# A change to a kernel

A Trainium2 kernel in Tile for eight cores. Each change is traced through the code before it is run; then its result is given, and at the end why.

## The inputs

From the reference program:

~~~python
D_MODEL = 1024
BATCH = 1
SEQ = 1024
DEPTH = 1
SSM_WIDTH = D_MODEL // 4
SSM_GROUP = 16
SSM_GROUPS = SSM_WIDTH // SSM_GROUP
SSM_STATE = 64
RET_HEAD_DIM = 64
RET_WIDTH = D_MODEL // 4
RET_HEADS = RET_WIDTH // RET_HEAD_DIM
RET_CHUNK = 128
ATT_HEAD_DIM = 64
ATT_WIDTH = D_MODEL // 2
ATT_HEADS = ATT_WIDTH // ATT_HEAD_DIM
DILATED_BRANCHES = ((128, 1), (512, 4), (2048, 16))
ATT_BLOCK = 128
MIX_WIDTH = SSM_WIDTH + RET_WIDTH + ATT_WIDTH
IN_WIDTH = SSM_WIDTH + 4 * RET_WIDTH + 3 * ATT_WIDTH
D_FF = 4 * D_MODEL
DEEPNORM_ALPHA = (2 * DEPTH) ** 0.25
DEEPNORM_BETA = (8 * DEPTH) ** -0.25
LN_EPS = 1e-5
DT_MIN = 1e-3
DT_MAX = 1e-1
kernel_name = "hymba_s5_retnet_longnet_deepnorm"
_first_inputs = setup_float32
_narrow_inputs = setup_float32
~~~

The reference program's inputs, by name, type and shape, before any split over the cores:

~~~text
x: bfloat16 [1, 1024, 1024]
w_in: bfloat16 [1, 1024, 2816]
ssm_lambda_re: bfloat16 [1, 16, 64]
ssm_lambda_im: bfloat16 [1, 16, 64]
ssm_b_re: bfloat16 [1, 16, 64, 16]
ssm_b_im: bfloat16 [1, 16, 64, 16]
ssm_c_re: bfloat16 [1, 16, 16, 64]
ssm_c_im: bfloat16 [1, 16, 16, 64]
ssm_d: bfloat16 [1, 256]
ssm_log_dt: bfloat16 [1, 16]
ssm_w_glu: bfloat16 [1, 256, 256]
ssm_b_glu: bfloat16 [1, 256]
ssm_out_norm: bfloat16 [1, 256]
ret_out_norm: bfloat16 [1, 256]
attn_out_norm: bfloat16 [1, 512]
w_out: bfloat16 [1, 1024, 1024]
ln1_w: bfloat16 [1, 1024]
ln1_b: bfloat16 [1, 1024]
mlp_w1: bfloat16 [1, 1024, 4096]
mlp_w2: bfloat16 [1, 4096, 1024]
ln2_w: bfloat16 [1, 1024]
ln2_b: bfloat16 [1, 1024]
~~~

## The kernel

This version passes the check below. Parts that the changes do not touch are left out, as marked.

~~~python
import math
import ml_dtypes
import numpy as np
import concourse.bass as bass
from concourse import mybir
from concourse.replica_groups import get_cc_xor_peer_info
bf = mybir.dt.bfloat16
f32 = mybir.dt.float32
AF = mybir.ActivationFunctionType
OP = mybir.AluOpType
AX = mybir.AxisListType
GROUPS = [list(range(8))]
ALPHA = 2.0 ** 0.25
EPS = 1e-5
NEG = -1e30
NW2A = 8
TWO_PI = 2.0 * math.pi
MAGIC = 1.5 * 2.0 ** 23
def input_shard_spec():
    return {}
def _consts():
    i = np.arange(128)
# ... lines 23 to 70 left out
def kernel(tc, ins, outs):
    nc = tc.nc
    V, S, P, T = nc.vector, nc.scalar, nc.gpsimd, nc.tensor
# ... lines 74 to 79 left out
    ET = mybir.EngineType
    with ExitStack() as es:
        cp = es.enter_context(tc.sbuf_pool(name="keep", bufs=1))
        early_cm = tc.sbuf_pool(name="early", bufs=1)
        ep_ = early_cm.__enter__()
        pp = es.enter_context(tc.psum_pool(name="ps", bufs=1))
        es.enter_context(tc.manual_schedule(engines={ET.PE, ET.DVE, ET.Activation}))
        def keep(shape, dt, name):
            return cp.tile(shape, dt, name=name)
        def early(shape, dt, name, tag=None, bufs=1):
            return ep_.tile(shape, dt, tag=tag or name, bufs=bufs, name=name)
        def psum(shape, dt=f32, tag="B"):
            return pp.tile(shape, dt, tag="ps" + tag, bufs={"A": 3, "B": 2}.get(tag, 1), name="ps")
# ... lines 93 to 96 left out
        pid_s = nc.sync.partition_id()
        cb = keep([128, cb_np.shape[1]], bf, "cb")
        nc.sync.dma_start(out=cb[:, 0:128], in_=cb_d[:, 0:128])
        def C(n, a=0, b=None):
            o, w = cbo[n]
            return cb[:, o + a:o + (w if b is None else b)]
        xin = []
        def load_x(b):
            t = early([128, 2, 1024], bf, "xin", bufs=4)
            nc.sync.dma_start(out=t[:], in_=x[256 * b:256 * b + 256, :].rearrange("(b p) f -> p b f", p=128))
            xin.extend([t[:, 0, :], t[:, 1, :]])
        wz = early([128, 8, 384], bf, "wz")
        def load_wz(eng, pid, half, j):
            if j < 2:
                eng.dma_start(out=wz[:, :, 128 * j + 64:128 * j + 128], in_=w_in[:, :, bass.ds(half * 64 + 256 + 256 * j, 64)])
            eng.dma_start(out=wz[:, :, 128 * j:128 * j + 64], in_=w_in[:, :, bass.ds(pid * 64 + 1280 + 512 * j, 64)])
# ... lines 113 to 117 left out
        load_wz(nc.scalar, pid_a, pid_a // 2, 0)
        half_s = pid_s // 2
        load_wz(nc.sync, pid_s, half_s, 1)
        load_wz(nc.sync, pid_s, half_s, 2)
        load_x(2)
        load_x(3)
        nc.scalar.dma_start(out=cf[:], in_=cf_d[:, :])
        for g in range(2):
            nc.scalar.dma_start(out=ldt[64 * g:64 * g + 64, :], in_=ins["ssm_log_dt"][0:1, bass.ds(pid_a * 2 + g, 1)].to_broadcast([64, 1]))
        nc.scalar.dma_start(out=lam[:, 0:1], in_=ins["ssm_lambda_re"][0].rearrange("g n -> (g n)")[bass.ds(pid_a * 128, 128)].rearrange("(p o) -> p o", o=1))
        nc.scalar.dma_start(out=lam[:, 1:2], in_=ins["ssm_lambda_im"][0].rearrange("g n -> (g n)")[bass.ds(pid_a * 128, 128)].rearrange("(p o) -> p o", o=1))
        nc.gpsimd.dma_start(out=wz[:, :, 320:352], in_=w_in[:, :, bass.ds(pid_g * 32 + 768, 32)])
        nc.gpsimd.dma_start(out=wz[:, :, 352:384], in_=w_in[:, :, bass.ds(pid_g * 32, 32)])
        per = keep([128, 4], f32, "per")
        nc.gpsimd.dma_start(out=per[:], in_=per_d[bass.ds(pid_g, 1), :].to_broadcast([128, 4]))
        braw = early([128, 2, 16], bf, "braw")
        craw = early([32, 2, 64], bf, "craw")
        dsk = early([32, 1], bf, "dsk")
        for ri, (bn, cn) in enumerate((("ssm_b_re", "ssm_c_re"), ("ssm_b_im", "ssm_c_im"))):
            nc.gpsimd.dma_start(out=braw[:, ri, :], in_=ins[bn][0, bass.ds(pid_g * 2, 2)].rearrange("g p h -> (g p) h"))
            nc.gpsimd.dma_start(out=craw[:, ri, :], in_=ins[cn][0, bass.ds(pid_g * 2, 2)].rearrange("g h p -> (g h) p"))
        nc.gpsimd.dma_start(out=dsk[:], in_=ins["ssm_d"][0, bass.ds(pid_g * 32, 32)].rearrange("(p o) -> p o", o=1))
        def F(n, a=0, b=None):
            o, w = cfo[n]
            return cf[:, o + a:o + (w if b is None else b)]
        bbd = early([128, 2, 32], bf, "bbd")
        V.memset(bbd[:], 0.0)
        cnat = early([32, 2, 2, 64], bf, "cnat")
        nc.sync.dma_start(out=cb[:, 128:], in_=cb_d[:, 128:])
        xo = keep([128, 1024], bf, "xo")
        nc.sync.dma_start(out=xo[:], in_=x[bass.ds(pid_s * 128, 128), :])
        wrg = cp.tile([128, 8, 256], bf, tag="wrg", name="wrg")
        nc.sync.dma_start(out=wrg[:], in_=w_in[:, :, 1024:1280])
        wglu = keep([128, 2, 256], bf, "wglu")
        bglu = keep([128, 2], bf, "bglu")
        nc.sync.dma_start(out=wglu[:], in_=ins["ssm_w_glu"][0].rearrange("(q s) c -> q s c", s=2))
        nc.sync.dma_start(out=bglu[:], in_=ins["ssm_b_glu"][0].rearrange("(q s) -> q s", s=2))
        nwb = keep([128, 8], bf, "nwb")
        for nm_, a, n in (("attn_out_norm", 0, 4), ("ret_out_norm", 4, 2), ("ssm_out_norm", 6, 2)):
            nc.sync.dma_start(out=nwb[:, a:a + n], in_=ins[nm_][0].rearrange("(q s) -> q s", s=n))
        ln1 = keep([128, 2, 8], bf, "ln1")
        nc.sync.dma_start(out=ln1[:, 0, :], in_=ins["ln1_w"][0].rearrange("(k p) -> p k", p=128))
        nc.sync.dma_start(out=ln1[:, 1, :], in_=ins["ln1_b"][0].rearrange("(k p) -> p k", p=128))
        bulk = []
        def big(dst, src):
            d_ = nc.sync.dma_start(out=dst, in_=src)
            if len(bulk) >= 2:
                tc.add_manual_dep(d_.ins, bulk[-2].ins.name, mybir.DependencyInfo(mybir.DependencyClass.Sync, mybir.DependencyReason.DATA),
                                  reason="two bulk loads in flight")
            bulk.append(d_)
        wo = cp.tile([128, 8, 1024], bf, tag="wo", name="wo")
        w_out = ins["w_out"][0]
        big(wo[:, 4:6, :], w_out[256:512, :].rearrange("(q s) c -> q s c", s=2))
        big(wo[:, 6:8, :], w_out[0:256, :].rearrange("(q s) c -> q s c", s=2))
        big(wo[:, 0:4, :], w_out[512:1024, :].rearrange("(q s) c -> q s c", s=4))
        w1 = keep([128, 8, 4096], bf, "w1")
        w1d = ins["mlp_w1"][0].rearrange("(k p) c -> p k c", p=128)
        for j in range(8):
            big(w1[:, :, 512 * j:512 * j + 512], w1d[:, :, 512 * j:512 * j + 512])
        w2a = keep([128, NW2A, 1024], bf, "w2a")
        w2d = ins["mlp_w2"][0].rearrange("(f p) c -> p f c", p=128)
        for j in range(NW2A // 4):
            big(w2a[:, 4 * j:4 * j + 4, :], w2d[:, 4 * j:4 * j + 4, :])
        send = keep([128, 8, 128], bf, "send")
        sflat = send[:].rearrange("p r t -> p (r t)")
        xT = early([128, 8, 1024], bf, "xT")
        z = [early([128, 1024], bf, "z%d" % c) for c in range(3)]
        zr = early([128, 1024], bf, "zr")
        def do_x(b, on_act):
            tp = psum([128, 8, 128], bf, tag="A" if b % 2 else "B")
            for k in range(8):
                T.transpose(tp[:, k, :], xin[b][:, 128 * k:128 * k + 128], C("eye"))
            (S.copy if on_act else V.tensor_copy)(xT[:, :, 128 * b:128 * b + 128], tp[:])
        def do_z(hb, c, on_act):
            zp = psum([128, 512], tag="po%d" % (1 + c % 2) if hb else "A")
            for k in range(8):
                T.matmul(zp[:], lhsT=wz[:, k, 128 * c:128 * c + 128], rhs=xT[:, k, 512 * hb:512 * hb + 512],
                         start=k == 0, stop=k == 7)
            dst = z[c][:, 512 * hb:512 * hb + 512]
            if c == 0:
                V.tensor_scalar(dst, zp[:], F("mq"), None, OP.mult)
                S.activation(zr[:, 512 * hb:512 * hb + 512], zp[:], AF.Identity, scale=F("mr"))
            elif on_act:
                S.copy(dst, zp[:])
            else:
                V.tensor_copy(dst, zp[:])
        lamf = early([128, 2], f32, "lamf")
        dt = early([128, 1], f32, "dt")
        lt = early([128, 2], f32, "lt")
        th = early([128, 1], f32, "th")
        ang = early([128, 2, 17], f32, "ang")
        trg = early([128, 2, 17], f32, "trg")
        phi = early([128, 1], f32, "phi")
        cang = early([128, 2, 128], f32, "cang")
        rot = early([128, 3, 128], f32, "rot")
        mag = early([128, 17], f32, "mag")
        dmat = early([128, 128], bf, "dmat")
        xi = early([128, 128], bf, "xi")
        zeta = early([128, 1], f32, "zeta")
        abias = early([128, 640], bf, "abias")
        apw = early([128, 2, 17], f32, "apw")
        rho = early([128, 2, 128], f32, "rho")
        fr = early([128, 8], f32, "fr")
        bb = early([128, 2, 32], f32, "bb")
        t32 = early([128, 2, 32], f32, "t32")
        bbb = early([128, 2, 32], bf, "bbb")
        cc = early([128, 2, 32], f32, "cc")
        G = early([128, 2, 12, 32], bf, "G")
        gt = early([128, 4, 9, 32], f32, "gt")
        et = early([128, 2, 8, 32], bf, "et")
        E = early([128, 4, 128], bf, "E")
        tm = early([128, 256], bf, "tm")
        dskf = early([128, 1], f32, "dskf")
        def reduce_angle(dst, src, shape, n):
            k_ = early(shape, f32, "ang" + n)
            V.tensor_scalar(k_[:], src, 1.0 / TWO_PI, MAGIC, OP.mult, OP.add)
            V.tensor_scalar(k_[:], k_[:], MAGIC, None, OP.subtract)
            c1 = 6.28125
            c2 = float(np.float32(TWO_PI - c1))
            V.scalar_tensor_tensor(dst, k_[:], -c1, src, OP.mult, OP.add)
            V.scalar_tensor_tensor(dst, k_[:], -c2, dst, OP.mult, OP.add)
            V.tensor_scalar(dst, dst, 3.141592, -3.141592, OP.min, OP.max)
        def tables_dt():
            S.activation(dt[:], ldt[:], AF.Exp)
            V.tensor_copy(lamf[:], lam[:])
            V.tensor_scalar(lt[:], lamf[:], dt[:], None, OP.mult)
            S.activation(mag[:], F("j"), AF.Exp, scale=lt[:, 0:1])
        def tables_ret():
            S.activation(dmat[:], F("rdiff"), AF.Exp, scale=per[:, 0:1])
            S.activation(xi[:], F("xi"), AF.Exp, scale=per[:, 0:1])
            S.activation(zeta[:], F("zeta"), AF.Exp, scale=per[:, 0:1])
        def tables_angle():
# ... lines 250 to 254 left out
            S.activation(trg[:], trg[:], AF.Sin)
            yield
            V.tensor_scalar(cang[:, 0, :], F("c"), phi[:], math.pi / 2, OP.mult, OP.add)
            V.tensor_scalar(cang[:, 1, :], F("c"), phi[:], None, OP.mult)
            yield
            reduce_angle(cang[:], cang[:], [128, 2, 128], "c")
            yield
            S.activation(rot[:, 0:2, :], cang[:], AF.Sin)
        def att_tables():
            V.tensor_scalar(abias[:, 0:256], C("att", 0, 256), per[:, 1:2], None, OP.mult)
            V.tensor_scalar(abias[:, 256:512], C("att", 0, 256), per[:, 3:4], None, OP.mult)
            V.tensor_scalar(abias[:, 512:640], C("att", 256, 384), per[:, 1:2], None, OP.mult)
# ... lines 267 to 292 left out
        def tables_c():
            V.tensor_tensor(cnat[:], craw[:].unsqueeze(2).to_broadcast([32, 2, 2, 64]),
                            C("cmask")[0:32].unsqueeze(1).unsqueeze(3).to_broadcast([32, 2, 2, 64]), OP.mult)
            yield
            cps = psum([128, 2, 32], bf)
            for ri in range(2):
                T.transpose(cps[:, ri, :], cnat[:, ri].rearrange("p g n -> p (g n)"), C("eye", 0, 32)[0:32, :])
            V.tensor_copy(cc[:], cps[:])
            dps = psum([128, 2])
            T.matmul(dps[:, 0:1], lhsT=C("rep")[0:32], rhs=dsk[:], start=True, stop=True)
            V.tensor_copy(dskf[:], dps[:, 0:1])
        def tables_big():
            def bj(a, n):
                return a.unsqueeze(2).to_broadcast([128, n, 32])
            def bc(a, n):
                return a.unsqueeze(1).to_broadcast([128, n, 32])
# ... lines 309 to 325 left out
        def tables_pe():
            tps = psum([128, 256])
            for tau in range(4):
                for ri in range(2):
                    T.matmul(tps[32 * tau:32 * tau + 32, :], lhsT=bbb[:, ri, :],
                             rhs=G[:, ri, 3 - tau:11 - tau, :].rearrange("p j c -> p (j c)"),
                             start=ri == 0, stop=ri == 1, tile_position=(0, 32 * tau))
            V.tensor_copy(tm[:], tps[:])
        def tables_e():
            eps_ps = psum([128, 4, 128], bf)
            for ri in range(2):
                for h in range(2):
                    T.transpose(eps_ps[:, 2 * ri + h, :], et[:, ri, 4 * h:4 * h + 4, :].rearrange("p t c -> p (t c)"), C("eye"))
            S.copy(E[:], eps_ps[:])
# ... lines 340 to 344 left out
        def do_v1(h):
            vp = psum([128, 4, 128], bf)
            for i_ in range(4):
                n = 4 * h + i_
                T.transpose(vp[:, i_, :], zc[:, 128 * n:128 * n + 128], C("eye"))
            V.tensor_copy(v1[:, 4 * h:4 * h + 4], vp[:, :, 0:96])
        def do_v2(h):
            zc2 = zc[:].rearrange("p (n i r) -> p n r i", n=2, r=4)
            vp = psum([128, 4, 128], bf)
            for r in range(4):
                T.transpose(vp[:, r, :], zc2[:, h, r, :], C("eye"))
            S.copy(v2[:, 4 * h:4 * h + 4], vp[:, :, 0:64])
        def do_v3():
            zc3 = zc[:].rearrange("p (i r) -> p r i", r=8)
            vp = psum([128, 8, 128], bf)
            for r in range(8):
                T.transpose(vp[:, r, :], zc3[:, r, :], C("eye"))
            S.copy(v3[:], vp[:, :, 0:64])
        u = early([128, 2, 128], bf, "u")
        r1 = early([128, 2, 128], f32, "r1")
        r2 = early([128, 2, 128], f32, "r2")
        ws = early([128, 2, 128], f32, "ws")
        sp = early([128, 2, 128], bf, "sp")
        y = early([128, 256], f32, "y")
        y2 = early([128, 256], f32, "y2")
        ge = early([128, 256], bf, "ge")
        def tab(i0):
            return rot[:, i0, :].unsqueeze(1).to_broadcast([128, 2, 128])
        def ssm_u():
            up = psum([128, 2, 128])
            zu = zc[96:128, :].rearrange("p (c h t) -> p h t c", h=2, t=4)
            for tau in range(4):
                for h in range(2):
                    T.matmul(up[32 * tau:32 * tau + 32, h, :], lhsT=C("eye", 96, 128)[96:128, :], rhs=zu[:, h, tau, :],
                             start=True, stop=True, tile_position=(96, 32 * tau))
            V.tensor_copy(u[:], up[:])
        def ssm_e():
            ep = psum([128, 2, 128])
            for ri in range(2):
                for h in range(2):
                    T.matmul(ep[:, ri, :], lhsT=E[:, 2 * ri + h, :], rhs=u[:, h, :], start=h == 0, stop=h == 1)
            S.copy(ws[:], ep[:])
            P.tensor_tensor(r1[:], ws[:], tab(0), OP.mult)
            P.tensor_tensor(r2[:, 0, :], ws[:, 1, :], rot[:, 1, :], OP.mult)
            P.tensor_tensor(r2[:, 1, :], ws[:, 0, :], rot[:, 2, :], OP.mult)
            P.tensor_tensor(r1[:], r1[:], r2[:], OP.add)
        def ssm_scan():
            V.tensor_tensor_scan(ws[:].rearrange("p a b -> p (a b)"), rho[:].rearrange("p a b -> p (a b)"),
                                 r1[:].rearrange("p a b -> p (a b)"), 0.0, OP.mult, OP.add)
            P.tensor_tensor(r1[:], ws[:], tab(0), OP.mult)
            P.tensor_tensor(r2[:, 0, :], ws[:, 1, :], rot[:, 2, :], OP.mult)
            P.tensor_tensor(r2[:, 1, :], ws[:, 0, :], rot[:, 1, :], OP.mult)
            P.memset(sp[:, :, 0:1], 0.0)
            P.tensor_tensor(sp[:, :, 1:128], r1[:, :, 0:127], r2[:, :, 0:127], OP.add)
        def ssm_y():
            yp = psum([128, 2, 128])
            for h in range(2):
                T.matmul(yp[:, h, :], lhsT=tm[:, 128 * h:128 * h + 128], rhs=u[:, 0, :], start=True, stop=False)
                if h == 1:
                    T.matmul(yp[:, h, :], lhsT=tm[:, 0:128], rhs=u[:, 1, :], start=False, stop=False)
                for ri in range(2):
                    T.matmul(yp[:, h, :], lhsT=G[:, ri, 4 + 4 * h:8 + 4 * h, :].rearrange("p j c -> p (j c)"), rhs=sp[:, ri, :],
                             start=False, stop=ri == 1)
            V.scalar_tensor_tensor(y[:], u[:].rearrange("p a b -> p (a b)"), dskf[:], yp[:].rearrange("p a b -> p (a b)"), OP.mult, OP.add)
            S.activation(y2[:], y[:], AF.Square)
            V.scalar_tensor_tensor(y2[:], y2[:], 0.044715, y[:], OP.mult, OP.mult)
            V.tensor_tensor(y2[:], y2[:], y[:], OP.add)
        def ssm_out():
            S.activation(y2[:], y2[:], AF.Tanh, scale=0.7978845608028654)
            sv = sflat[96:128, :].rearrange("p (c h t) -> p h t c", h=2, t=4)
            V.scalar_tensor_tensor(ge[:], y2[:], 1.0, y[:], OP.add, OP.mult)
            for tau in range(4):
                src = ge[32 * tau:32 * tau + 32, :].rearrange("p (h c) -> p h c", h=2)
                if tau % 2:
                    S.activation(sv[:, :, tau, :], src, AF.Copy, scale=0.5)
                else:
                    V.tensor_scalar(sv[:, :, tau, :], src, 0.5, None, OP.mult)
        pass
        rqx = early([128, 8, 128], bf, "rqx", tag="wz")
        sds = []
        rsb = early([128, 8, 96], bf, "rsb")
        gtab = early([128, 32, 7], f32, "gtab")
        def ret_tables():
            P.memset(rsb[:], 0.0)
            P.memset(gtab[:], 0.0)
            P.tensor_scalar(gtab[:], gtab[:], per[:, 2:3], None, OP.add)
            P.memset(gtab[:, :, 0:1], 0.0)
        def ret_kz():
            vp = psum([128, 8, 128], bf)
            for n in range(8):
                T.transpose(vp[:, n, :], z[1][:, 128 * n:128 * n + 128], C("eye"))
            V.tensor_scalar(kz[:], vp[:], zeta[:], None, OP.mult)
            P.tensor_tensor(rqx[:], zr[:].rearrange("p (n q) -> p n q", n=8),
                            xi[:].unsqueeze(1).to_broadcast([128, 8, 128]), OP.mult)
        def ret_kv():
            kvp = psum([128, 32, 7])
            for n in range(7):
                T.matmul(kvp[:, :, n], lhsT=kz[:, n, :], rhs=v1[:, n, 64:96], start=True, stop=True)
            rst = early([128, 32, 7], f32, "rst")
            V.tensor_tensor_scan(rst[64:128].rearrange("p a b -> p (a b)"), gtab[64:128].rearrange("p a b -> p (a b)"),
                                 kvp[64:128].rearrange("p a b -> p (a b)"), 0.0, OP.mult, OP.add)
            P.tensor_copy(rsb[64:128, 1:8, 64:96], rst[64:128].rearrange("p e n -> p n e"))
        def ret_s(hb):
            if not sds:
                sds.append(early([128, 8, 128], bf, "sd", tag="xin", bufs=4))
            sd = sds[0]
            sp_ = psum([128, 4, 128])
            for n in range(4 * hb, 4 * hb + 4):
                T.matmul(sp_[:, n - 4 * hb, :], lhsT=z[1][:, 128 * n:128 * n + 128], rhs=zr[:, 128 * n:128 * n + 128],
                         start=True, stop=True)
            V.tensor_tensor(sd[:, 4 * hb:4 * hb + 4, :], sp_[:], dmat[:].unsqueeze(1).to_broadcast([128, 4, 128]), OP.mult)
        def ret_o(hb):
            op_ = psum([128, 4, 128])
            for n in range(4 * hb, 4 * hb + 4):
                T.matmul(op_[0:96, n - 4 * hb, :], lhsT=v1[:, n, :], rhs=sds[0][:, n, :], start=True, stop=n == 0)
                if n:
                    T.matmul(op_[0:96, n - 4 * hb, :], lhsT=rsb[:, n, :], rhs=rqx[:, n, :], start=False, stop=True)
            S.copy(sflat[64:96, 512 * hb:512 * hb + 512], op_[64:96].rearrange("p n q -> p (n q)"))
        def warm(n):
            wp = psum([128, 512], tag="A")
            for _ in range(n):
                T.matmul(wp[:], lhsT=C("eye"), rhs=cb[:, 0:512], start=True, stop=True)
# ... lines 467 to 501 left out
        def stat(h):
            r = slice(64 * h, 64 * h + 64)
            for si, src in enumerate((mb, lsum)):
                V.tensor_tensor(X1[:, si, 4 * h:4 * h + 4], src[:, 4 * h:4 * h + 4].unsqueeze(2).to_broadcast([128, 4, 8]),
                                C("m8").unsqueeze(1).to_broadcast([128, 4, 8]), OP.mult)
                V.tensor_tensor(X2[:, si, h], src[:, 8 + 4 * h:12 + 4 * h].unsqueeze(1).to_broadcast([128, 2, 4]),
                                C("m2").unsqueeze(2).to_broadcast([128, 2, 4]), OP.mult)
                V.tensor_copy(hs[r, si, 2], src[r, 16:24])
            yield
            hp = psum([128, 2, 2, 8])
            for i_ in range(4):
                n = 4 * h + i_
                T.matmul(hp[:, :, 0], lhsT=C("w1h", 112 - 16 * n, 240 - 16 * n), rhs=X1[:, :, n], start=i_ == 0, stop=False)
            T.matmul(hp[:, :, 1], lhsT=C("w2h", 64 - 64 * h, 192 - 64 * h), rhs=X2[:, :, h].rearrange("p s b r -> p s (b r)"),
                     start=False, stop=True)
            V.tensor_copy(hs[r, :, 0:2], hp[r])
            V.tensor_reduce(hM[r], hs[r, 0].rearrange("p b c -> p c b"), AX.X, OP.max)
            V.tensor_tensor(he[r], hs[r, 0], hM[r].unsqueeze(1).to_broadcast([64, 3, 8]), OP.subtract)
            S.activation(he[r], he[r], AF.Exp)
            yield
            V.tensor_tensor(hl[r], hs[r, 1], he[r], OP.mult)
            V.tensor_reduce(hr[r, 0], hl[r].rearrange("p b c -> p c b"), AX.X, OP.add)
            V.reciprocal(hr[r, 1], hr[r, 0])
            V.tensor_tensor(hw[r], he[r], hr[r, 1].unsqueeze(1).to_broadcast([64, 3, 8]), OP.mult)
            V.tensor_tensor(Y1[:, :, 4 * h:4 * h + 4], hw[:, 0].unsqueeze(2).to_broadcast([128, 8, 4]),
                            C("n8", 4 * h, 4 * h + 4).unsqueeze(1).to_broadcast([128, 8, 4]), OP.mult)
            V.tensor_tensor(hb2[:], hw[:, 1], C("n2", h, h + 1).to_broadcast([128, 8]), OP.mult)
            yield
            bp = psum([128, 2, 4])
            for c in range(8):
                T.matmul(bp[:, 0], lhsT=C("zh", 7 - c, 135 - c), rhs=Y1[:, c, 4 * h:4 * h + 4], start=c == 0, stop=False)
            for b in range(2):
                T.matmul(bp[:, 1], lhsT=C("zh2", 1 - b, 129 - b), rhs=hb2[:, 4 * b:4 * b + 4], start=False, stop=b == 1)
            wb = early([128, 2, 4], f32, "wb%d" % h)
            V.tensor_copy(wb[:], bp[:])
            wbs[h] = wb
        def merge_b(h):
            r = slice(64 * h, 64 * h + 64)
            wb = wbs[h]
            hs = slice(4 * h, 4 * h + 4)
            V.tensor_tensor(osc[r, 2], po[2][r], hw[r, 2].unsqueeze(2).to_broadcast([64, 8, 64]), OP.mult)
            for br in range(2):
                V.tensor_tensor(osc[:, br, hs], po[br][:, hs], wb[:, br].unsqueeze(2).to_broadcast([128, 4, 64]), OP.mult)
            yield
            mp = psum([128, 512], tag="A")
            m3 = mp[0:64, :].rearrange("p (i r) -> p r i", r=8)
            for c in range(8):
                T.matmul(m3[:, c, :], lhsT=osc[:, 2, c, :], rhs=C("eye", 64 * h, 64 * h + 64), start=c == 0, stop=False)
            for i_ in range(4):
                T.matmul(mp[0:64, 128 * i_:128 * i_ + 128], lhsT=osc[:, 0, 4 * h + i_, :], rhs=C("eye"), start=False, stop=False)
            m2 = mp[0:64, :].rearrange("p (i r) -> p r i", r=4)
            for i_ in range(4):
                T.matmul(m2[:, i_, :], lhsT=osc[:, 1, 4 * h + i_, :], rhs=C("eye"), start=False, stop=i_ == 3)
            S.copy(sflat[0:64, 512 * h:512 * h + 512], mp[0:64, :])
        def scores(gi):
            g = gl[gi]
            w = blocks[g[0]][2][1] - blocks[g[0]][2][0]
            nb = len(g)
            sps = psum([128, nb, w], tag="A")
            for i_, b in enumerate(g):
                qa, ka, (b0, b1), vs = blocks[b]
                T.matmul(sps[:, i_, :], lhsT=qa, rhs=ka, start=True, stop=False)
                T.matmul(sps[:, i_, :], lhsT=C("eye"), rhs=abias[:, b0:b1], start=False, stop=True)
            cs = slice(g[0], g[0] + nb)
            V.tensor_reduce(mb[:, cs], sps[:], AX.X, OP.max)
            V.tensor_scalar(nm[:, cs], mb[:, cs], -1.0, None, OP.mult)
            pr = early([128, nb, w], bf, "pr", bufs=3)
            for i_, b in enumerate(g):
                S.activation(pr[:, i_, :], sps[:, i_, :], AF.Exp, bias=nm[:, b:b + 1], accum_out=lsum[:, b:b + 1])
            return pr, nb * w // 128
        def ptrans(st_):
            pr, ns = st_
            ptp = psum([128, ns, 128], bf, tag="A")
            prf = pr[:].rearrange("p a (b c) -> p (a b) c", c=128)
            for s_ in range(ns):
                T.transpose(ptp[:, s_, :], prf[:, s_, :], C("eye"))
            pt = early([128, ns, 128], bf, "pt", bufs=3)
            V.tensor_copy(pt[:], ptp[:])
            return pt
        def pvmm(gi, pt):
            s_ = 0
            for b in gl[gi]:
                vs = blocks[b][3]
                for vi, va in enumerate(vs):
                    T.matmul(po[b // 8][:, b % 8, :], lhsT=pt[:, s_, :], rhs=va, start=vi == 0, stop=vi == len(vs) - 1)
                    s_ += 1
        xoT = cp.tile([128, 8, 128], bf, tag="xoT", name="xoT")
        gate = keep([128, 2, 128], f32, "gate")
        nwf = keep([128, 8], f32, "nwf")
        mh = keep([128, 4], f32, "mh")
        bgf = keep([128, 2], f32, "bgf")
        wrgv = wrg[:].rearrange("p k (q s) -> p k s q", s=2)
        def do_gate():
            tp = psum([128, 8, 128], bf)
            for k_ in range(8):
                T.transpose(tp[:, k_, :], xo[:, 128 * k_:128 * k_ + 128], C("eye"))
            S.copy(xoT[:], tp[:])
            yield
            gp = psum([128, 2, 128])
            for s in range(2):
                for k_ in range(8):
                    T.matmul(gp[:, s, :], lhsT=wrgv[:, k_, s], rhs=xoT[:, k_, :], start=k_ == 0, stop=k_ == 7)
            S.activation(gate[:], gp[:], AF.Tanh, scale=0.5)
            V.scalar_tensor_tensor(gate[:], gate[:], 1.0, gp[:], OP.add, OP.mult)
        def fold_wo(s):
            V.tensor_scalar(wo[:, s, :], wo[:, s, :], nwf[:, s:s + 1], None, OP.mult)
        def own_consts():
            P.tensor_copy(nwf[:, 0:4], nwb[:, 0:4])
            P.tensor_scalar(nwf[:, 4:8], nwb[:, 4:8], 0.5, None, OP.mult)
            P.memset(mh[:], -0.5)
            P.tensor_scalar(bgf[:], bglu[:], 0.5, None, OP.mult)
        ym = keep([128, 4, 128], bf, "ym")
        rs = keep([128, 5], f32, "rs")
        rsx = keep([128, 5, 32], bf, "rsx")
        rn = keep([128, 2], f32, "rn")
        rnx = keep([128, 128], bf, "rnx")
        own = {}
        wglv = wglu[:].rearrange("p k (q s) -> p k s q", s=2)
        def rms(dst, src, scale):
            V.tensor_scalar(dst, src, scale, EPS, OP.mult, OP.add)
            P.tensor_tensor(dst, dst, mh[:, 0:1], OP.pow)
        def own_a():
            d = own["d"] = early([128, 2, 128], f32, "d", tag="gt")
            dq = early([128, 2, 128], bf, "dq", tag="kz")
            mp = psum([128, 128])
            for s in range(2):
                T.matmul(mp[:], lhsT=C("blk"), rhs=rb[:, s, :], start=s == 0, stop=s == 1)
            V.tensor_tensor(d[:], rb[:, 0:2, :], mp[:].unsqueeze(1).to_broadcast([128, 2, 128]), OP.subtract)
            S.activation(dq[:], d[:], AF.Square)
            yield
            vp2 = psum([128, 4])
            for s in range(2):
                T.matmul(vp2[:], lhsT=dq[:, s, :], rhs=C("blk4"), start=s == 0, stop=s == 1)
            V.tensor_scalar(rs[:, 0:4], vp2[:], EPS, None, OP.add)
            P.tensor_tensor(rs[:, 0:4], rs[:, 0:4], mh[:], OP.pow)
        def own_b():
            d = own["d"]
            se = early([128, 2, 128], f32, "se", tag="xin", bufs=4)
            sqs = early([128, 2, 128], bf, "sqs", tag="et")
            sg = psum([128, 2, 128])
            for so in range(2):
                for s in range(2):
                    T.matmul(sg[:, so, :], lhsT=wglv[:, s, so], rhs=rb[:, 2 + s, :], start=s == 0, stop=s == 1)
            for s in range(2):
                S.activation(se[:, s, :], sg[:, s, :], AF.Tanh, bias=bgf[:, s:s + 1], scale=0.5)
            V.tensor_copy(rsx[:, 0:4], rs[:, 0:4].unsqueeze(2).to_broadcast([128, 4, 32]))
            yield
            rsp = psum([128, 128])
            T.matmul(rsp[:], lhsT=rsx[:, 0:4].rearrange("p a b -> p (a b)"), rhs=C("eye"), start=True, stop=True)
            V.scalar_tensor_tensor(se[:], se[:], 1.0, rb[:, 2:4, :], OP.add, OP.mult)
            S.activation(sqs[:], se[:], AF.Square)
            V.tensor_tensor(d[:], d[:], rsp[:].unsqueeze(1).to_broadcast([128, 2, 128]), OP.mult)
            for s in range(2):
                V.scalar_tensor_tensor(ym[:, s, :], d[:, s, :], nwf[:, 4 + s:5 + s], gate[:, s, :], OP.mult, OP.mult)
            yield
            rp = psum([128, 2])
            for s in range(2):
                T.matmul(rp[:, 0:1], lhsT=sqs[:, s, :], rhs=C("ones", 0, 1), start=s == 0, stop=s == 1)
            rms(rn[:, 0:1], rp[:, 0:1], 1.0 / 1024)
            V.tensor_copy(rnx[:], rn[:, 0:1].to_broadcast([128, 128]))
            yield
            rnp = psum([128, 128])
            T.matmul(rnp[:], lhsT=rnx[:], rhs=C("eye"), start=True, stop=True)
            for s in range(2):
                V.scalar_tensor_tensor(ym[:, 2 + s, :], se[:, s, :], nwf[:, 6 + s:7 + s], rnp[:], OP.mult, OP.mult)
            yield
            acc = own["acc"]
            for hf in range(2):
                cs = slice(512 * hf, 512 * hf + 512)
                hps = psum([128, 512], tag="A")
                for s in range(4):
                    T.matmul(hps[:], lhsT=ym[:, s, :], rhs=wo[:, 4 + s, cs], start=s == 0, stop=s == 3)
                V.tensor_tensor(acc[:, cs], acc[:, cs], hps[:], OP.add)
                V.bn_stats(own["st"][:, hf, :], acc[:, cs])
        SC, PT = {}, {}
        def sc(g):
            SC[g] = scores(g)
        def tr(g):
            PT[g] = ptrans(SC[g])
        def pv(g):
            pvmm(g, PT[g])
        rb = keep([128, 4, 128], bf, "rb")
        ab = keep([128, 4, 128], bf, "ab")
        ta = tables_angle()
        do_x(0, 0)
        do_x(1, 0)
        do_x(2, 0)
        do_x(3, 0)
        do_z(0, 0, 1)
        tables_dt()
        do_z(0, 1, 1)
        next(ta)
        do_z(0, 2, 1)
        do_x(4, 1)
        next(ta)
        do_x(5, 1)
        next(ta)
        next(ta, None)
        do_x(6, 0)
        do_x(7, 0)
        tables_ret()
        att_tables()
        do_v1(0)
        do_v2(0)
        def H(g):
            next(g, None)
        tc_, st0, st1, mb0, mb1 = tables_c(), stat(0), stat(1), merge_b(0), merge_b(1)
        gt_, oa, ob = do_gate(), own_a(), own_b()
        sc(0)
        sc(1)
        own_consts()
        ret_tables()
        do_z(1, 0, 0)
        tr(0)
        sc(2)
        tables_small()
        pv(0)
        do_z(1, 1, 1)
        tr(1)
        sc(3)
        pv(1)
        do_z(1, 2, 0)
        po.extend(psum([128, 8, 64], tag="po%d" % i_) for i_ in (1, 2))
        H(tc_)
        tr(2)
        do_v3()
        sc(4)
        H(tc_)
        pv(2)
        ssm_u()
        tables_big()
        tr(3)
        do_v1(1)
        sc(5)
        do_v2(1)
        pv(3)
        tr(4)
        ret_kz()
        sc(6)
        ret_s(0)
        pv(4)
        ret_kv()
        tables_e()
        tr(5)
        H(st0)
        sc(7)
        ssm_e()
        pv(5)
        H(st0)
        tr(6)
        tables_pe()
        ret_s(1)
        ssm_scan()
        sc(8)
        H(st0)
        pv(6)
        ret_o(0)
        ret_o(1)
        tr(7)
        H(st0)
        with tc.collective(replica_groups=GROUPS, shared_outs=[rb[:], ab[:]], sems=3) as ccol:
            ra, rs_, rc = ccol.sems
            def exchange(a):
                inc = ccol.remote_dma_broadcast_einops(rb[:, 2 * a:2 * a + 2], send[64 + 32 * a:96 + 32 * a], remote_sem=(ra, rs_)[a],
                                                       rearrange="R (p s) S f -> S (R p) s f", sizes={"p": 16})
                ccol.wait_inc((ra, rs_)[a], inc, acquire=[rb[:, 2 * a:2 * a + 2]])
            exchange(0)
            ssm_y()
            sc(9)
            H(gt_)
            pv(7)
            tr(8)
            ssm_out()
            exchange(1)
            H(st1)
            H(gt_)
            tr(9)
            H(st1)
            pv(8)
            warm(2)
            H(st1)
            H(mb0)
            pv(9)
            H(oa)
            H(mb0)
            H(st1)
            H(mb1)
            warm(1)
            H(oa)
            H(ob)
            H(mb1)
            inc = ccol.remote_dma_broadcast_einops(ab[:], send[0:64], remote_sem=rc, rearrange="R (p s) S f -> S (R p) s f", sizes={"p": 16})
            gate_dma = ccol.last_trigger
            ccol.wait_inc(rc, inc, acquire=[ab[:]])
            fold_wo(0)
            fold_wo(1)
            H(ob)
            fold_wo(2)
            fold_wo(3)
            warm(1)
            H(ob)
            asq = cp.tile([128, 4, 128], bf, tag="xoT", name="asq")
            S.activation(asq[:], ab[:], AF.Square)
            rp = psum([128, 2])
            for s in range(4):
                T.matmul(rp[:, 0:1], lhsT=asq[:, s, :], rhs=C("ones", 0, 1), start=s == 0, stop=s == 3)
            rms(rn[:, 1:2], rp[:, 0:1], 1.0 / 512)
            H(ob)
            st = own["st"] = keep([128, 2, 6], f32, "st")
            acc = own["acc"] = cp.tile([128, 1024], f32, tag="wrg", name="acc")
            P.tensor_scalar(acc[:], xo[:], ALPHA, None, OP.mult)
            for hf in range(2):
                cs = slice(512 * hf, 512 * hf + 512)
                hps = psum([128, 512], tag="A")
                for s in range(4):
                    T.matmul(hps[:], lhsT=ab[:, s, :], rhs=wo[:, s, cs], start=s == 0, stop=s == 3)
                V.scalar_tensor_tensor(acc[:, cs], hps[:], rn[:, 1:2], acc[:, cs], OP.mult, OP.add)
            H(ob)
        early_cm.__exit__(None, None, None)
        lp = es.enter_context(tc.sbuf_pool(name="late", bufs=1, reuse_waits="tile"))
        def late(shape, dt, name):
            return lp.tile(shape, dt, name=name)
        lnb = late([128, 4, 1024], bf, "lnb")
        w2b = late([128, 32 - NW2A, 1024], bf, "w2b")
        def behind_exchange(d_):
            tc.add_manual_dep(d_.ins, gate_dma.ins.name, mybir.DependencyInfo(mybir.DependencyClass.Sync, mybir.DependencyReason.DATA),
                              reason="weights behind the exchange")
        for j in range(NW2A // 4, 8):
            behind_exchange(nc.sync.dma_start(out=w2b[:, 4 * j - NW2A:4 * j + 4 - NW2A, :], in_=w2d[:, 4 * j:4 * j + 4, :]))
            if j == NW2A // 4:
                for q_, nm_ in enumerate(("ln1_w", "ln1_b", "ln2_w", "ln2_b")):
                    behind_exchange(nc.sync.dma_start(out=lnb[:, q_, :], in_=ins[nm_][0:1, :].to_broadcast([128, 1024])))
        acc = own["acc"]
        warm(14)
        mv = keep([128, 2], f32, "mv")
        V.bn_aggr(mv[:], st[:].rearrange("p a b -> p (a b)"))
        rsd = keep([128, 1], f32, "rsd")
        rms(rsd[:], mv[:, 1:2], 1.0)
        xn = late([128, 1024], bf, "xn")
        x1T = late([128, 8, 128], bf, "x1T")
        lnc = late([128, 2, 8], f32, "lnc")
        V.tensor_copy(lnc[:], ln1[:])
        nmr = late([128, 1], f32, "nmr")
        V.scalar_tensor_tensor(nmr[:], mv[:, 0:1], -1.0, rsd[:], OP.mult, OP.mult)
        V.tensor_scalar(xn[:, 0:512], acc[:, 0:512], mv[:, 0:1], rsd[:], OP.subtract, OP.mult)
        S.activation(xn[:, 512:1024], acc[:, 512:1024], AF.Identity, scale=rsd[:], bias=nmr[:])
        for hf in range(2):
            tp = psum([128, 4, 128], bf)
            for k_ in range(4):
                c_ = 128 * (4 * hf + k_)
                T.transpose(tp[:, k_, :], xn[:, c_:c_ + 128], C("eye"))
            for k_ in range(4):
                q_ = 4 * hf + k_
                if hf:
                    S.activation(x1T[:, q_, :], tp[:, k_, :], AF.Identity, scale=lnc[:, 0, q_:q_ + 1], bias=lnc[:, 1, q_:q_ + 1])
                else:
                    V.tensor_scalar(x1T[:, q_, :], tp[:, k_, :], lnc[:, 0, q_:q_ + 1], lnc[:, 1, q_:q_ + 1], OP.mult, OP.add)
        x1 = late([128, 1024], bf, "x1")
        P.tensor_tensor(x1[:], xn[:], lnb[:, 0, :], OP.mult)
        P.tensor_tensor(x1[:], x1[:], lnb[:, 1, :], OP.add)
        gat = cp.tile([128, 8, 1024], bf, tag="wo", name="gat")
        h1 = late([128, 32, 128], bf, "h1")
        for j in range(8):
            hps = psum([128, 4, 128], tag="A")
            order = [(i_, k_) for k_ in range(8) for i_ in range(4)] if j == 0 else [(i_, k_) for i_ in range(4) for k_ in range(8)]
            for n_, (i_, k_) in enumerate(order):
                f = 4 * j + i_
                T.matmul(hps[:, i_, :], lhsT=w1[:, k_, 128 * f:128 * f + 128], rhs=x1T[:, k_, :], start=(n_ if j == 0 else k_) == 0,
                         stop=n_ == 31 if j == 0 else k_ == 7)
            rl = lp.tile([128, 4, 128], bf, tag="rl", bufs=2, name="rl")
            S.activation(rl[:], hps[:], AF.Relu)
            V.tensor_tensor(h1[:, 4 * j:4 * j + 4, :], rl[:], rl[:], OP.mult)
            V.memset(gat[:, j, :], 0.0)
        y2s = late([128, 1024], f32, "y2s")
        st2 = late([128, 3, 6], f32, "st2")
        for q_, (c0, c1) in enumerate(((0, 512), (512, 896), (896, 1024))):
            cs = slice(c0, c1)
            hps = psum([128, c1 - c0], tag="po%d" % q_)
            for f in range(32):
                T.matmul(hps[:], lhsT=h1[:, f, :], rhs=w2a[:, f, cs] if f < NW2A else w2b[:, f - NW2A, cs], start=f == 0, stop=f == 31)
            V.scalar_tensor_tensor(y2s[:, cs], x1[:, cs], ALPHA, hps[:], OP.mult, OP.add)
            V.bn_stats(st2[:, q_, :], y2s[:, cs])
        mv2 = late([128, 2], f32, "mv2")
        V.bn_aggr(mv2[:], st2[:].rearrange("p a b -> p (a b)"))
# ... lines 886 to 888 left out
        on = late([128, 1024], bf, "on")
        parts = [slice(256 * q_, 256 * q_ + 256) for q_ in range(4)]
        for cs in parts[0:2]:
            V.scalar_tensor_tensor(y2s[:, cs], y2s[:, cs], mv2[:, 0:1], lnb[:, 2, cs], OP.subtract, OP.mult)
        V.scalar_tensor_tensor(nmr2[:], mv2[:, 0:1], -1.0, rsd2[:], OP.mult, OP.mult)
        for cs in parts[0:2]:
            V.scalar_tensor_tensor(on[:, cs], y2s[:, cs], rsd2[:], lnb[:, 3, cs], OP.mult, OP.add)
        for cs in parts[2:4]:
            S.activation(on[:, cs], y2s[:, cs], AF.Identity, scale=rsd2[:], bias=nmr2[:])
        for cs in parts[2:4]:
            V.tensor_tensor(on[:, cs], on[:, cs], lnb[:, 2, cs], OP.mult)
            V.tensor_tensor(on[:, cs], on[:, cs], lnb[:, 3, cs], OP.add)
        with tc.collective(replica_groups=GROUPS, shared_outs=[gat[:]], sems=4) as ccol:
            for arm in tc.SwitchCoreId([ET.Pool]):
                rank = arm.logical % 8
                to = get_cc_xor_peer_info(arm.logical, rank, node_id_4=arm.node_id_4)
                for q_, cs in enumerate(parts):
                    ccol.remote_dma(gat[:, rank, cs], on[:, cs], remote_sem=ccol.sems[q_], pid=to.peer_pid, routing_id=to.peer_routing_id,
                                    dma_engine_mask=to.peer_dma_mask)
                if rank == 0:
                    n_inc = sum(bin(get_cc_xor_peer_info(arm.logical ^ r, r, node_id_4=arm.node_id_4).peer_dma_mask).count("1") for r in range(8))
                    for q_, cs in enumerate(parts):
                        ccol.wait_inc(ccol.sems[q_], n_inc, acquire=[gat[:, :, cs]])
        for cs in parts:
            nc.sync.dma_start(out=out[0].rearrange("(r p) f -> p r f", r=8, p=128)[:, :, cs], in_=gat[:, :, cs])
~~~

## The check

Each version is built for the chip and then run in the instruction-level simulator with its race detector on. The run must end, and the outputs must be finite and agree with the reference within bounds. A version can fail by a data race, a semaphore race, a deadlock, NaN or inf, wrong values, a read of memory that it has not written, or a refusal by the build. The simulator fills memory that was never written with NaN and refuses most reads of bytes that still belong to an earlier tile. Tile gives a tile its slot at its first write; tiles of one tag take their slots in the order in which the code first writes them, while other ready work may be reordered; a deadlock over slots is found when the kernel is built.

## Change 1, to the kernel above

~~~diff
--- before.py
+++ after.py
@@ -167,17 +167,17 @@
             bulk.append(d_)
         wo = cp.tile([128, 8, 1024], bf, tag="wo", name="wo")
         w_out = ins["w_out"][0]
+        big(wo[:, 0:4, :], w_out[512:1024, :].rearrange("(q s) c -> q s c", s=4))
         big(wo[:, 4:6, :], w_out[256:512, :].rearrange("(q s) c -> q s c", s=2))
         big(wo[:, 6:8, :], w_out[0:256, :].rearrange("(q s) c -> q s c", s=2))
-        big(wo[:, 0:4, :], w_out[512:1024, :].rearrange("(q s) c -> q s c", s=4))
         w1 = keep([128, 8, 4096], bf, "w1")
         w1d = ins["mlp_w1"][0].rearrange("(k p) c -> p k c", p=128)
-        for j in range(8):
-            big(w1[:, :, 512 * j:512 * j + 512], w1d[:, :, 512 * j:512 * j + 512])
+        for j in range(16):
+            big(w1[:, :, 256 * j:256 * j + 256], w1d[:, :, 256 * j:256 * j + 256])
         w2a = keep([128, NW2A, 1024], bf, "w2a")
         w2d = ins["mlp_w2"][0].rearrange("(f p) c -> p f c", p=128)
-        for j in range(NW2A // 4):
-            big(w2a[:, 4 * j:4 * j + 4, :], w2d[:, 4 * j:4 * j + 4, :])
+        for j in range(NW2A // 2):
+            big(w2a[:, 2 * j:2 * j + 2, :], w2d[:, 2 * j:2 * j + 2, :])
         send = keep([128, 8, 128], bf, "send")
         sflat = send[:].rearrange("p r t -> p (r t)")
         xT = early([128, 8, 1024], bf, "xT")
@@ -407,6 +407,7 @@
                              start=False, stop=ri == 1)
             V.scalar_tensor_tensor(y[:], u[:].rearrange("p a b -> p (a b)"), dskf[:], yp[:].rearrange("p a b -> p (a b)"), OP.mult, OP.add)
             S.activation(y2[:], y[:], AF.Square)
+            yield
             V.scalar_tensor_tensor(y2[:], y2[:], 0.044715, y[:], OP.mult, OP.mult)
             V.tensor_tensor(y2[:], y2[:], y[:], OP.add)
         def ssm_out():
@@ -602,6 +603,7 @@
                 for k_ in range(8):
                     T.matmul(gp[:, s, :], lhsT=wrgv[:, k_, s], rhs=xoT[:, k_, :], start=k_ == 0, stop=k_ == 7)
             S.activation(gate[:], gp[:], AF.Tanh, scale=0.5)
+            yield
             V.scalar_tensor_tensor(gate[:], gate[:], 1.0, gp[:], OP.add, OP.mult)
         def fold_wo(s):
             V.tensor_scalar(wo[:, s, :], wo[:, s, :], nwf[:, s:s + 1], None, OP.mult)
@@ -665,14 +667,13 @@
             for s in range(2):
                 V.scalar_tensor_tensor(ym[:, 2 + s, :], se[:, s, :], nwf[:, 6 + s:7 + s], rnp[:], OP.mult, OP.mult)
             yield
-            acc = own["acc"]
+            acc = own["acc"] = cp.tile([128, 1024], f32, tag="wrg", name="acc")
             for hf in range(2):
                 cs = slice(512 * hf, 512 * hf + 512)
                 hps = psum([128, 512], tag="A")
                 for s in range(4):
                     T.matmul(hps[:], lhsT=ym[:, s, :], rhs=wo[:, 4 + s, cs], start=s == 0, stop=s == 3)
-                V.tensor_tensor(acc[:, cs], acc[:, cs], hps[:], OP.add)
-                V.bn_stats(own["st"][:, hf, :], acc[:, cs])
+                V.scalar_tensor_tensor(acc[:, cs], xo[:, cs], ALPHA, hps[:], OP.mult, OP.add)
         SC, PT = {}, {}
         def sc(g):
             SC[g] = scores(g)
@@ -706,7 +707,7 @@
         def H(g):
             next(g, None)
         tc_, st0, st1, mb0, mb1 = tables_c(), stat(0), stat(1), merge_b(0), merge_b(1)
-        gt_, oa, ob = do_gate(), own_a(), own_b()
+        gt_, oa, ob, sy = do_gate(), own_a(), own_b(), ssm_y()
         sc(0)
         sc(1)
         own_consts()
@@ -720,6 +721,8 @@
         tr(1)
         sc(3)
         pv(1)
+        for s in range(4):
+            fold_wo(s)
         do_z(1, 2, 0)
         po.extend(psum([128, 8, 64], tag="po%d" % i_) for i_ in (1, 2))
         H(tc_)
@@ -751,14 +754,15 @@
         tr(6)
         tables_pe()
         ret_s(1)
-        ssm_scan()
         sc(8)
         H(st0)
+        ssm_scan()
         pv(6)
         ret_o(0)
         ret_o(1)
+        H(gt_)
+        H(st0)
         tr(7)
-        H(st0)
         with tc.collective(replica_groups=GROUPS, shared_outs=[rb[:], ab[:]], sems=3) as ccol:
             ra, rs_, rc = ccol.sems
             def exchange(a):
@@ -766,57 +770,55 @@
                                                        rearrange="R (p s) S f -> S (R p) s f", sizes={"p": 16})
                 ccol.wait_inc((ra, rs_)[a], inc, acquire=[rb[:, 2 * a:2 * a + 2]])
             exchange(0)
-            ssm_y()
             sc(9)
-            H(gt_)
             pv(7)
             tr(8)
+            H(mb0)
+            H(st1)
+            H(sy)
+            H(st1)
+            H(gt_)
+            H(mb0)
+            tr(9)
+            H(sy)
+            H(gt_)
+            pv(8)
+            pv(9)
+            H(st1)
             ssm_out()
             exchange(1)
-            H(st1)
-            H(gt_)
-            tr(9)
-            H(st1)
-            pv(8)
-            warm(2)
-            H(st1)
-            H(mb0)
-            pv(9)
             H(oa)
-            H(mb0)
+            warm(1)
             H(st1)
             H(mb1)
+            H(ob)
+            H(oa)
             warm(1)
-            H(oa)
-            H(ob)
             H(mb1)
             inc = ccol.remote_dma_broadcast_einops(ab[:], send[0:64], remote_sem=rc, rearrange="R (p s) S f -> S (R p) s f", sizes={"p": 16})
             gate_dma = ccol.last_trigger
             ccol.wait_inc(rc, inc, acquire=[ab[:]])
-            fold_wo(0)
-            fold_wo(1)
             H(ob)
-            fold_wo(2)
-            fold_wo(3)
             warm(1)
             H(ob)
             asq = cp.tile([128, 4, 128], bf, tag="xoT", name="asq")
             S.activation(asq[:], ab[:], AF.Square)
+            warm(1)
+            H(ob)
             rp = psum([128, 2])
             for s in range(4):
                 T.matmul(rp[:, 0:1], lhsT=asq[:, s, :], rhs=C("ones", 0, 1), start=s == 0, stop=s == 3)
             rms(rn[:, 1:2], rp[:, 0:1], 1.0 / 512)
             H(ob)
-            st = own["st"] = keep([128, 2, 6], f32, "st")
-            acc = own["acc"] = cp.tile([128, 1024], f32, tag="wrg", name="acc")
-            P.tensor_scalar(acc[:], xo[:], ALPHA, None, OP.mult)
+            st = keep([128, 2, 6], f32, "st")
+            acc = own["acc"]
             for hf in range(2):
                 cs = slice(512 * hf, 512 * hf + 512)
                 hps = psum([128, 512], tag="A")
                 for s in range(4):
                     T.matmul(hps[:], lhsT=ab[:, s, :], rhs=wo[:, s, cs], start=s == 0, stop=s == 3)
                 V.scalar_tensor_tensor(acc[:, cs], hps[:], rn[:, 1:2], acc[:, cs], OP.mult, OP.add)
-            H(ob)
+                V.bn_stats(st[:, hf, :], acc[:, cs])
         early_cm.__exit__(None, None, None)
         lp = es.enter_context(tc.sbuf_pool(name="late", bufs=1, reuse_waits="tile"))
         def late(shape, dt, name):
~~~

### Trace

1. The hunks, in order.
 - Bulk loads: `wo[:, 0:4]` now loads first; `w1` goes in 16 pieces of 256 columns, `w2a` in `NW2A // 2` pieces of 2.
 - `ssm_y`: a `yield` after the `Square`; y, y2, one PSUM tile of tag B.
 - `do_gate`: a `yield` after the `Tanh`; gate and gp (tag B).
 - `own_b`, last stage: it creates `acc` (tag "wrg") and writes it from `xo` and `hps`; `bn_stats` leaves.
 - The generator list gains `sy`.
 - `fold_wo` for 0..3 moves to just after `pv(1)`.
 - `ssm_scan`, the first `H(gt_)` and the last `H(st0)` move ahead of the collective block.
 - Inside that block the H calls are reordered; the Pool write of `acc` goes; `st` becomes a local name with `bn_stats` at the end.

2. Bulk ranges. For w1, j=0 gives columns 0:256, j=7 gives 1792:2048, j=15 gives 3840:4096, so all 4096 are covered. For w2a, 8 // 2 = 4 trips give 0:2, 2:4, 4:6, 6:8, all eight. The three wo pieces still cover 0:8. `bulk[-2]` always names an earlier DMA in the same sync order, so the added dependencies point backwards. Closed.

3. Does the early `fold_wo` have its operands? It reads `wo[:, s, :]` for s=0..3 and `nwf[:, s:s + 1]`. `own_consts()` stands after `sc(1)`, before `pv(1)`, and writes `nwf[:, 0:4]` from nwb on Pool. The wo rows come from the now-first bulk load, whose queue predecessors are input loads. Tile places the waits. The readers of `wo[:, 0:4]` are the final matmuls, and each row is folded once. This holds.

4. Stage counts of the generators.
 - `do_gate`: two yields, three stages; `H(gt_)` comes after `ret_o(1)`, after the second `H(st1)`, and after the second `H(sy)`: three.
 - `ssm_y`: two stages, two `H(sy)`, both before `ssm_out()`.
 - `stat(0)` and `stat(1)`: four stages each. `H(st0)` is called four times. `H(st1)` is called after the first `H(mb0)`, after the first `H(sy)`, after `pv(9)` and after `warm(1)`: four.
 - `merge_b`: two each. `own_a`: two. `own_b`: four yields, five stages, and there are five `H(ob)`.
 No stage is lost; order is the remaining matter.

5. Is `H(mb0)` too early now that it precedes `pv(8)`? It reads `po[2][r]` (blocks 16-23) and `po[br][:, 0:4]` (blocks 0-3, 8-11). The group list `gl` lies in left-out lines. But `stat(0)` stage 1 reads `src[:, 0:4]`, `src[:, 8:12]` and `src[r, 16:24]`, and it runs before `sc(7)` in both versions. In the passing code the `scores` calls for those columns therefore belong to groups 0..6. Their `pv(0)`..`pv(6)` and `pv(7)` are all issued before the moved `H(mb0)`. `wbs[0]` and `hw[0:64]` come from four finished `H(st0)`. The initial contents of osc and hw lie in left-out lines, and nothing is claimed about them. mb0 stage 2 still precedes mb1 stage 1.

6. PSUM slots across the new yields. `yp` is read by the `y` instruction before the yield, so it needs nothing afterwards. `gp` is held until the third `H(gt_)`. Between come mb0 stage 2 (tag A), `tr(9)` (tag A) and sy stage 2 (no PSUM). No tag-B tile is first written while gp waits, so two slots suffice. For `pr` (3 slots), `sc(9)` comes after `tr(7)`, leaving 8 and 9 live; for `pt`, 8 and 9 are live together. No cycle here.

7. `acc` in `own_b`. Tag "wrg" has one slot: wrg is 8*256*2 = 4096 bytes, acc 1024*4 = 4096. The last wrg reader is the matmul of do_gate stage 2, long before the fifth `H(ob)`. The line `V.scalar_tensor_tensor(acc[:, cs], xo[:, cs], ALPHA, hps[:], OP.mult, OP.add)` has one PSUM tensor input, which VectorE permits: the Trainium skill's page "PSUM — Partial Sum Buffer" allows at most one. `own["acc"]` is set in stage 5, before `acc = own["acc"]`. `st` is written by `bn_stats` for both halves before `bn_aggr`.

8. The order of own_a against own_b. The new sequence after `exchange(1)` is: `H(oa)`, `warm(1)`, `H(st1)`, `H(mb1)`, `H(ob)`, `H(oa)`, `warm(1)`, `H(mb1)`. The old one had both `H(oa)` before the first `H(ob)`. What does stage 1 of own_b consume?
 - `d = own["d"]`: set by own_a stage 1, so present.
 - `rb[:, 2 + s, :]`: acquired by `exchange(1)`.
 - `bgf`: from `own_consts`.
 - `V.tensor_copy(rsx[:, 0:4], rs[:, 0:4].unsqueeze(2).to_broadcast([128, 4, 32]))`, before own_b's first `yield`: it reads `rs[:, 0:4]`.

9. Who writes `rs[:, 0:4]` before that? `rs = keep([128, 5], f32, "rs")` only names the tile. The writers are `V.tensor_scalar(rs[:, 0:4], vp2[:], EPS, None, OP.add)` and `P.tensor_tensor(rs[:, 0:4], rs[:, 0:4], mh[:], OP.pow)`. Both stand after own_a's `yield`, in its second stage. The printed code holds no other writer; `rms` is called on `rn`, `rsd` and possibly in left-out tail lines, after this point. The left-out earlier parts precede the definition of rs.
 So the copy to rsx is recorded and issued on DVE before the first write of rs. DVE is under `manual_schedule`, so program order stands, and dependency tracking cannot make a read wait for a later write; it would make that write wait for the read. rs has had no first write, hence no slot and no data of its own.

10. Could the value be unused? Stage 2 runs `T.matmul(rsp[:], lhsT=rsx[:, 0:4]..., rhs=C("eye"), ...)`, then `V.tensor_tensor(d[:], d[:], rsp[:]...)` and `ym[:, s, :]`, which reach acc. rsx is not rewritten after own_a stage 2, so the value is used. If the read itself were let through, NaN would follow in ym.

11. Remaining places. `exchange(1)` follows `ssm_out`, and the third broadcast follows `H(mb1)` stage 2, so the send rows are filled. asq (tag "xoT") comes after the last xoT read in do_gate stage 2. Nothing else turns up.

12. Weighing. Counts, slots and moved merges close. One fault stands: own_b's first stage now precedes own_a's second, so the copy into `rsx` reads `rs[:, 0:4]` before anything has written it. It is certain on every schedule, and the read comes before any NaN could spread from it. The forecast is a failure by a read of memory never written, with NaN as the lesser alternative label.

Verdict before the run: it reads memory that it has not written, or goes out of bounds (chance of passing: 3 in 100).

### Result

The version read memory that it had not written, or went out of bounds.

~~~text
concourse.bass_interp.WorkerFailure: Worker process crashed during simulation: 1 (exit code 1), 2 (exit code 1), 3 (exit code 1), 4 (exit code 1), 5 (exit code 1), 6 (exit code 1), 7 (exit code 1), 8 (exit code 1)
Worker 1 raised RuntimeError: Attempt to read data for sbuf tensor rs_263 (id: 98) accessed memory that's uninitialized
(The other workers' errors are in this exception's `raised`, and on stderr.)
~~~

## Trying a fix

Step 9 names it: tensor `rs_263` is the tile `rs`, and the first `H(ob)` copies `rs[:, 0:4]` into `rsx` before the second `H(oa)` writes it. All 8 workers stop. Exchanging these two calls supplies that write first and leaves the remaining reordering alone.

~~~diff
--- before.py
+++ after.py
@@ -792,6 +792,6 @@
             H(st1)
             H(mb1)
+            H(oa)
             H(ob)
-            H(oa)
             warm(1)
             H(mb1)
~~~

With `H(oa)` ahead of `H(ob)`, both writers of `rs[:, 0:4]` precede the copy, so it becomes an ordinary dependency between Pool and DVE. The counts stay at two and five stages, and neither exchanged stage keeps a PSUM tile across its end. What remains is a second fault hidden behind the first, most likely in the early `H(mb0)` or in the new place of `acc`; the printed lines show none. Chance of passing: 89 in 100.

The patched version passed the check.

The run confirms the cause, and the patched version passed, though not on a chip. The patch cures the fault: both writes to `rs[:, 0:4]` now precede the copy. It gives up having the first stage of `own_b` between the two stages of `own_a`. Moving the `rsx` copy to just after that generator's first `yield` could have kept this order. The run tested no other hunk alone.

## Why change 1 failed

The rule is the check's: most reads of memory not written are refused, this copy of `rs[:, 0:4]` among them. That each `next` runs one stage comes from the code. Tile tracks dependencies in the order of the trace, so a later-traced write of the same bytes waits for the read and is never put ahead of it. Before the change, both `H(oa)` calls stood ahead of the first `H(ob)`.

A chip would be harmed too (not run): `rsx` would take stale bytes. The code settles that the value is used.

The trace in hindsight. The forecast was right, by the true cause. Steps 8 and 9 decided it, by listing what the first stage of `own_b` consumes and finding the only printed writers behind the `yield` of `own_a`.

Step 1 is false in "`ssm_scan`, the first `H(gt_)` and the last `H(st0)` move ahead of the collective block": `ssm_scan()` and the last `H(st0)` already stood ahead of it; only `H(gt_)` crosses.

The stage counts of step 4 recount correctly.

Step 5 leans on left-out lines for `gl`, and says so. The failing run alone does not settle steps 5 and 7; the patched version keeps those moves and passed, so in the simulator they do no harm together, though none was tested alone.

To carry over. When a change reorders the steps of interleaved generators, list for each moved stage every tile it reads before its next `yield`, and check that the stage writing that tile has already been stepped; Tile does not put a later-traced write of those bytes first, whether or not the engine is manually scheduled.
